# A change to a kernel

A Trainium2 kernel in Tile. Each change is traced through the code before it is run; then its result is given, and at the end why.

## The inputs

From the reference program:

~~~python
D_MODEL = 1024
BATCH = 1
SEQ = 1024
DEPTH = 2
N_MIXERS = 2
D_TOK = 3 * D_MODEL // 4
D_MEM = D_MODEL - D_TOK
HG_EXPAND = 128
HG_HEADS = D_TOK // HG_EXPAND
HG_VDIM = D_TOK // HG_HEADS
HG_CHUNK = 64
GM_CHUNK = 128
GM_GROUPS = 6
GM_GDIM = D_TOK // GM_GROUPS
MEM_LEN = 256
MEM_HEADS = 4
MEM_HDIM = D_MEM // MEM_HEADS
D_FF = -(-8 * D_MODEL // (3 * 256)) * 256
N_A = (DEPTH + 1) // 2
N_B = DEPTH // 2
EPS = 1e-6
kernel_name = "hybrid_hgrn2_gmlp_memxattn"
_first_inputs = setup_inputs
_narrow_inputs = setup_inputs
_drawn_inputs = setup_inputs
def setup_inputs(seed: int = 0) -> dict:
    key = jax.random.key(seed)
    ks = jax.random.split(key, 20)
    f32 = jnp.float32
    def nrm(k, shape, s):
        return jax.random.normal(k, shape, f32) * s
    return {
        "x": nrm(ks[0], (BATCH, SEQ, D_MODEL), 1.0),
        "mem": nrm(ks[1], (BATCH, MEM_LEN, D_MODEL), 1.0),
        "mix_norm": 1.0 + nrm(ks[2], (DEPTH, D_MODEL), 0.02),
        "mem_norm": 1.0 + nrm(ks[3], (DEPTH, D_MODEL), 0.02),
        "w_mem_kv": nrm(ks[4], (DEPTH, D_MODEL, 2 * D_MEM), D_MODEL ** -0.5),
        "w_out": nrm(ks[5], (DEPTH, D_TOK + D_MEM, D_MODEL), (D_TOK + D_MEM) ** -0.5),
        "hg_w_in": nrm(ks[6], (N_A, D_MODEL, 4 * D_TOK + D_MEM), D_MODEL ** -0.5),
        "hg_lb": nrm(ks[7], (DEPTH + 1, D_TOK), 0.5),
        "hg_onorm": 1.0 + nrm(ks[8], (N_A, D_TOK), 0.02),
        "gm_w_in": nrm(ks[9], (N_B, D_MODEL, 2 * D_TOK + D_MEM), D_MODEL ** -0.5),
        "gm_ln_g": 1.0 + nrm(ks[10], (N_B, D_TOK), 0.02),
        "gm_ln_b": nrm(ks[11], (N_B, D_TOK), 0.02),
        "gm_ws": nrm(ks[12], (N_B, GM_GROUPS, GM_CHUNK, GM_CHUNK), GM_CHUNK ** -0.5),
        "gm_bs": 1.0 + nrm(ks[13], (N_B, GM_GROUPS, GM_CHUNK), 0.02),
        "ffn_norm": 1.0 + nrm(ks[14], (DEPTH, D_MODEL), 0.02),
        "w_ffn_in": nrm(ks[15], (DEPTH, D_MODEL, 2 * D_FF), D_MODEL ** -0.5),
        "w_ffn_out": nrm(ks[16], (DEPTH, D_FF, D_MODEL), D_FF ** -0.5),
        "final_norm": 1.0 + nrm(ks[17], (D_MODEL,), 0.02),
    }
def setup_inputs(seed=0):
    import zlib
    import numpy as np
    out = dict(_first_inputs(seed))
    spreads = {}
    factors = {'mem_norm': 8.0,
     'hg_onorm': 5.107,
     'gm_ln_g': 8.0,
     'gm_ln_b': 8.0,
     'gm_bs': 6.528,
     'ffn_norm': 2.962,
     'final_norm': 2.87}
    for name, (base, spread) in spreads.items():
        noise = np.random.default_rng([zlib.crc32(name.encode()), seed]).standard_normal(out[name].shape)
        drawn = base * np.exp(spread * noise) if base else spread * noise
        out[name] = __import__('jax').numpy.asarray(drawn.astype(out[name].dtype))
    for name, factor in factors.items():
        out[name] = (out[name] * factor).astype(out[name].dtype)
    return out
def setup_inputs(seed=0):
    out = dict(_narrow_inputs(seed))
    wider = {'gm_ln_g': 8.31, 'gm_ln_b': 8.3, 'gm_bs': 6.9, 'final_norm': 3.23}
    for name, times in wider.items():
        mean = out[name].mean()
        out[name] = (mean + times * (out[name] - mean)).astype(out[name].dtype)
    return out
def setup_inputs(seed=0):
    import zlib
    import numpy as np
    out = dict(_drawn_inputs(seed))
    spreads = {}
    factors = {}
    for name, (base, spread) in spreads.items():
        noise = np.random.default_rng([zlib.crc32(name.encode()), seed]).standard_normal(out[name].shape)
        drawn = base * np.exp(spread * noise) if base else spread * noise
        out[name] = __import__('jax').numpy.asarray(drawn.astype(out[name].dtype))
    for name, factor in factors.items():
        out[name] = (out[name] * factor).astype(out[name].dtype)
    return out
~~~

## The kernel

This version passes the check below.

~~~python
from contextlib import ExitStack
import numpy as np
import concourse.bass as bass
import concourse.tile as tile
from concourse import mybir
from concourse._compat import with_exitstack
F32 = mybir.dt.float32
F32R = mybir.dt.float32r
U8 = mybir.dt.uint8
AF = mybir.ActivationFunctionType
ALU = mybir.AluOpType
AX = mybir.AxisListType
P = 128
D = 1024
S = 1024
HALF = 512
KB = D // P
D_TOK = 768
D_MEM = 256
HEADS = 6
M = 256
F_BLOCKS = 22
D_FF = F_BLOCKS * P
EPS = 1e-6
LEVELS = 7
MAIN_AHEAD = 2
LN_EXP_SET = 6
MEM_TAGS = [
    [("f", 4), ("q", 4)] * 4,
    [("k", 2), ("sc", 2), ("g", 2), ("pts", 2)] * 2,
]
C_MIX, C_MEMN, C_FFN, C_FIN, C_ON, C_LNG, C_LNB, C_LB = 0, 16, 32, 48, 56, 62, 68, 74
N_COLS = 92
U_KV = [0, 4]
U_V0 = 8
U_HEAD = 14
U_QM = [32, 40]
U_V1 = 34
U_U = 42
U_WO = [48, 56]
U_FI = [64, 130]
U_FO = [108, 174]
N_UNITS = 196
@with_exitstack
def trunk(ctx: ExitStack, tc: tile.TileContext, xT, memT, wu, cols, wT, bs, ident_in, out):
    nc = tc.nc
    const = ctx.enter_context(tc.tile_pool(name="const", bufs=1))
    xp = ctx.enter_context(tc.tile_pool(name="xp", bufs=16))
    hp = ctx.enter_context(tc.tile_pool(name="hp", bufs=32))
    wp = ctx.enter_context(tc.tile_pool(name="wp", bufs=1))
    nrm = ctx.enter_context(tc.tile_pool(name="nrm", bufs=2))
    ps_mm = ctx.enter_context(tc.tile_pool(name="ps_mm", bufs=4, space=bass.MemoryType.PSUM))
    ps_sm = ctx.enter_context(tc.tile_pool(name="ps_sm", bufs=4, space=bass.MemoryType.PSUM))
    dram = ctx.enter_context(tc.tile_pool(name="dram", bufs=1, space=bass.MemoryType.DRAM))
    def mm_ps():
        return ps_mm.tile([P, HALF], F32, name="mm", tag="mm")
    def sm_ps():
        return ps_sm.tile([P, HALF], F32, name="sm", tag="sm")
    cl = const.tile([P, N_COLS], F32, name="cl")
    nc.sync.dma_start(out=cl, in_=cols)
    mk = const.tile([P, LEVELS - 1, 256], U8, name="mk")
    ones_d = const.tile([P, P], F32, name="ones_d")
    nc.vector.memset(ones_d, 1.0 / D)
    ones_v = const.tile([P, P], F32, name="ones_v")
    nc.vector.memset(ones_v, 1.0 / P)
    gn = const.tile([P, C_LNG], F32, name="gn")
    nc.vector.tensor_scalar(gn, cl[:, :C_LNG], -0.5, None, op0=ALU.mult)
    def gain(c):
        return gn[:, c : c + 1]
    order = []
    order += [U_QM[0], U_QM[0] + 1, U_V0, U_V0 + 1]
    order += [U_KV[0] + i for i in range(4)] + [U_KV[1] + i for i in range(4)]
    for h in range(HEADS):
        if h in (2, 4):
            order += [U_V0 + h, U_V0 + h + 1]
        order += [U_HEAD + 3 * h, U_HEAD + 3 * h + 1]
    order += [U_HEAD + 3 * h + 2 for h in range(HEADS)]
    order += [U_WO[0] + i for i in range(8)]
    def ffn_order(layer):
        r = []
        for g in range(11):
            u = [U_FI[layer] + 2 * f + i for f in (2 * g, 2 * g + 1) for i in range(2)]
            if g == 0:
                r += u
            elif g < 10:
                r += u[:2] + [U_FO[layer] + 2 * g - 2, U_FO[layer] + 2 * g - 1] + u[2:]
            else:
                r += u + [U_FO[layer] + i for i in range(18, 22)]
        return r
    order += ffn_order(0)
    order += [U_V1 + i for i in range(6)] + [U_QM[1], U_QM[1] + 1] + [U_U + i for i in range(6)]
    order += [U_WO[1] + i for i in range(8)]
    order += ffn_order(1)
    ready = {}
    state = {"n": 0, "fetched": 0}
    raws = {}
    def fetch_unit():
        u = order[state["fetched"]]
        state["fetched"] += 1
        raws[u] = wp.tile([P, 1024], F32, name="raw", tag="raw", bufs=2)
        nc.sync.dma_start(out=raws[u], in_=wu[u])
    def load_unit():
        u = order[state["n"]]
        state["n"] += 1
        if u not in raws:
            fetch_unit()
        raw = raws.pop(u)
        wh = wp.tile([P, 1024], F32R, name="wh", tag="wh", bufs=5)
        nc.scalar.copy(wh, raw)
        wl = wp.tile([P, 1024], F32R, name="wl", tag="wl", bufs=5)
        nc.vector.tensor_tensor(wl, raw, wh.bitcast(F32), op=ALU.subtract)
        ready[u] = (wh, wl)
    def unit(u):
        while u not in ready:
            load_unit()
        for _ in range(MAIN_AHEAD):
            at = order.index(u) + MAIN_AHEAD
            if state["n"] <= at and state["n"] < len(order):
                load_unit()
        return ready[u]
    def split(src, name="h"):
        hi = hp.tile([P, HALF], F32R, name=name, tag="h")
        nc.scalar.copy(hi, src)
        lo = hp.tile([P, HALF], F32R, name=name, tag="h")
        nc.vector.tensor_tensor(lo, src, hi.bitcast(F32), op=ALU.subtract)
        return hi, lo
    def mm3(ps, a, b, first, last):
        (ah, al), (bh, bl) = a, b
        nc.tensor.matmul(ps, ah, bh, start=first, stop=False)
        nc.tensor.matmul(ps, ah, bl, start=False, stop=False)
        nc.tensor.matmul(ps, al, bh, start=False, stop=last)
    def cut(pair, sl):
        return pair[0][:, sl], pair[1][:, sl]
    def fm_unit(u, acts, kbs=range(KB), split_kb=None):
        w = unit(u)
        ps = mm_ps()
        kbs = list(kbs)
        for i, kb in enumerate(kbs):
            mm3(ps, cut(w, slice(kb * P, (kb + 1) * P)), acts[kb], i == 0, i == len(kbs) - 1)
        return ps
    def load_log_tables():
        nc.scalar.add_instruction(
            mybir.InstLoadActFuncSet(name=nc.get_next_instruction_name(), act_func_set_id=LN_EXP_SET, ins=[], outs=[])
        )
    class Sum:
        def __init__(self, adder=None, n=HALF, reload=True):
            self.acc, self.tail, self.adder, self.n, self.reload = None, None, adder or nc.gpsimd, n, reload
        def add(self, src, last=False):
            sq = nrm.tile([P, HALF], F32, name="sq", tag="sq" if self.acc is not None else "acc")[:, : self.n]
            square = nc.scalar.activation(sq, src, AF.Square)
            self.square = square if self.reload else None
            if self.acc is None:
                self.acc = sq
            elif last:
                self.tail = sq
            else:
                self.adder.tensor_tensor(self.acc, self.acc, sq, op=ALU.add)
        def rstd(self):
            ps = sm_ps()[:, : self.n]
            nc.tensor.matmul(ps, ones_d, self.acc, start=True, stop=self.tail is None)
            if self.tail is not None:
                nc.tensor.matmul(ps, ones_d, self.tail, start=False, stop=True)
            return rsqrt(ps, self.square, self.n)
    def rsqrt(ps, after, n=HALF):
        r = nrm.tile([P, HALF], F32, name="r", tag="r")[:, :n]
        a = nrm.tile([P, HALF], F32, name="a", tag="a")[:, :n]
        nc.vector.tensor_scalar(a, ps, EPS, None, op0=ALU.add)
        if after is not None:
            with tc.issue_after(after.ins):
                load_log_tables()
        nc.scalar.activation(r, a, AF.Ln)
        nc.scalar.activation(r, r, AF.Exp, scale=-0.5)
        nc.vector.tensor_tensor(a, a, r, op=ALU.mult)
        nc.vector.tensor_tensor(a, a, r, op=ALU.mult)
        nc.vector.scalar_tensor_tensor(r, a, -3.0, r, op0=ALU.add, op1=ALU.mult)
        return r
    def normed(xt, r, col):
        res = []
        for kb in range(KB):
            hf = nrm.tile([P, HALF], F32, name="hf", tag="hf")
            nc.vector.scalar_tensor_tensor(hf, xt[kb], gain(col + kb), r, op0=ALU.mult, op1=ALU.mult)
            res.append(split(hf))
        return res
    load_log_tables()
    xin = [[], []]
    def load_x(half):
        for kb in range(KB):
            t = xp.tile([P, HALF], F32, name="xin", tag="x")
            nc.sync.dma_start(out=t, in_=xT[kb, half])
            xin[half].append(t)
    load_x(0)
    fetch_unit()
    fetch_unit()
    load_x(1)
    ident = const.tile([P, P], F32, name="ident")
    nc.sync.dma_start(out=ident, in_=ident_in)
    acts = [None, None]
    def norm_in(half):
        s = Sum(nc.gpsimd if half else nc.vector, reload=False)
        for kb in range(KB):
            s.add(xin[half][kb])
        acts[half] = normed(xin[half], s.rstd(), C_MIX)
    norm_in(0)
    def together(*chains):
        chains = list(chains)
        while chains:
            chains = [c for c in chains if next(c, chains) is not chains]
    def attention(layer, pool, qm, b, half, into):
        both = [[], []]
        for tp in range(2):
            for j in range(2):
                hd = slice(j * 64, j * 64 + 64)
                ps = sm_ps()
                for i in range(2):
                    t = 2 * tp + i
                    nc.tensor.matmul(
                        ps[:, i * M : (i + 1) * M], qm[hd, t * P : (t + 1) * P], kT[layer][hd, b, :], start=True, stop=True
                    )
                st = pool.tile([P, 8], F32, name="st", tag="st", bufs=4)
                nc.vector.tensor_reduce(st[:, 0:2], ps.rearrange("p (i m) -> p i m", i=2), axis=AX.X, op=ALU.max)
                nc.vector.tensor_scalar(st[:, 2:4], st[:, 0:2], -0.125, None, op0=ALU.mult)
                pr = pool.tile([P, 2, M], F32, name="pr", tag="pr", bufs=4)
                for i in range(2):
                    nc.scalar.activation(
                        pr[:, i, :], ps[:, i * M : (i + 1) * M], AF.Exp, bias=st[:, 2 + i : 3 + i], scale=0.125,
                        accum_out=st[:, 4 + i : 5 + i],
                    )
                nc.vector.reciprocal(st[:, 6:8], st[:, 4:6])
                for i in range(2):
                    nc.vector.tensor_scalar(pr[:, i, :], pr[:, i, :], st[:, 6 + i : 7 + i], None, op0=ALU.mult)
                both[j].append(pr)
                yield
        po = sm_ps()
        for mb in range(2):
            for j in range(2):
                pt = sm_ps()
                for t in range(4):
                    nc.tensor.transpose(
                        pt[:, t * P : (t + 1) * P], both[j][t // 2][:, t % 2, mb * P : (mb + 1) * P], ident
                    )
                pts = pool.tile([P, HALF], F32, name="pts", tag="pts", bufs=2)
                nc.scalar.copy(pts, pt)
                nc.tensor.matmul(
                    po[j * 64 : j * 64 + 64, :], vm[layer][:, mb, b * P + j * 64 : b * P + j * 64 + 64], pts,
                    start=(mb == 0), stop=(mb == 1),
                )
                yield
        o = xp.tile([P, HALF], F32, name="mo", tag="x")
        nc.scalar.copy(o, po)
        into[half][6 + b] = o
    def out_proj(layer, heads, x_old, k_order):
        hs = [[None] * KB, [None] * KB]
        for half in range(2):
            for kb in k_order:
                hs[half][kb] = split(heads[half][kb])
        xn = [[None] * KB, [None] * KB]
        sums = [Sum(), Sum()]
        acts = [None, None]
        LAG = 3
        seq = [(i, 0) for i in range(LAG)]
        for i in range(KB):
            seq.append((i, 1))
            if i + LAG < KB:
                seq.append((i + LAG, 0))
        a_last = seq.index((KB - 1, 0))
        for n, (d, half) in enumerate(seq):
            t = xp.tile([P, HALF], F32, name="xn", tag="x")
            tc.keep_in_program_order(nc.sync.dma_start(out=t, in_=x_old[d, half]))
            ps = fm_unit(U_WO[layer] + d, hs[half], k_order)
            nc.vector.tensor_tensor(t, ps, t, op=ALU.add)
            xn[half][d] = t
            sums[half].add(t)
            if n == a_last or n == len(seq) - 1:
                acts[half] = normed(xn[half], sums[half].rstd(), C_FFN + layer * KB)
        return xn, acts
    def ffn(layer, pool, xn, acts, done):
        hid = {}
        def f_in(f, half):
            pg = fm_unit(U_FI[layer] + 2 * f, acts[half])
            pu = fm_unit(U_FI[layer] + 2 * f + 1, acts[half])
            sg = nrm.tile([P, HALF], F32, name="sq", tag="sq")
            nc.scalar.activation(sg, pg, AF.Silu)
            hf = nrm.tile([P, HALF], F32, name="hf", tag="hf")
            nc.vector.tensor_tensor(hf, pu, sg, op=ALU.mult)
            hi = pool.tile([P, HALF], F32R, name="hh", tag="hid", bufs=16)
            nc.scalar.copy(hi, hf)
            lo = pool.tile([P, HALF], F32R, name="hl", tag="hid", bufs=16)
            nc.vector.tensor_tensor(lo, hf, hi.bitcast(F32), op=ALU.subtract)
            hid[f, half] = (hi, lo)
        def f_out(g, half, last=None):
            ws = [unit(U_FO[layer] + f) for f in (2 * g, 2 * g + 1)]
            for d in range(KB):
                ps = mm_ps()
                for i in range(2):
                    mm3(ps, cut(ws[i], slice(d * P, (d + 1) * P)), hid[2 * g + i, half], i == 0, i == 1)
                nc.vector.tensor_tensor(xn[half][d], ps, xn[half][d], op=ALU.add)
                if last is not None:
                    last.add(xn[half][d])
        for g in range(11):
            if g == 0:
                for half in range(2):
                    for f in range(2):
                        f_in(f, half)
                continue
            for half in range(2):
                f_in(2 * g, half)
            if g < 10:
                for half in range(2):
                    f_out(g - 1, half)
            for half in range(2):
                f_in(2 * g + 1, half)
        for half in range(2):
            s = Sum()
            f_out(9, half)
            f_out(10, half, s)
            done(half, s.rstd())
    lb = const.tile([P, HEADS], F32, name="lb")
    oml = const.tile([P, HEADS], F32, name="oml")
    lt = const.tile([P, 24], F32, name="lt")
    l3 = cl[:, C_LB : C_LB + 18].rearrange("p (r h) -> p r h", r=3)
    nc.vector.tensor_tensor(lt[:, :6], l3[:, 0], l3[:, 1], op=ALU.max)
    nc.vector.tensor_tensor(lt[:, :6], lt[:, :6], l3[:, 2], op=ALU.max)
    le = lt[:, 6:24].rearrange("p (r h) -> p r h", r=3)
    for i in range(3):
        nc.vector.tensor_tensor(le[:, i], l3[:, i], lt[:, :6], op=ALU.subtract)
    nc.scalar.activation(lt[:, 6:24], lt[:, 6:24], AF.Exp)
    nc.vector.tensor_tensor(lt[:, :6], le[:, 0], le[:, 1], op=ALU.add)
    nc.vector.tensor_tensor(lt[:, :6], lt[:, :6], le[:, 2], op=ALU.add)
    nc.vector.reciprocal(lt[:, :6], lt[:, :6])
    nc.vector.tensor_tensor(lb, le[:, 0], lt[:, :6], op=ALU.mult)
    nc.vector.tensor_scalar(oml, lb, -1.0, 1.0, op0=ALU.mult, op1=ALU.add)
    heads = [[None] * KB, [None] * KB]
    with tc.tile_pool(name="m0", bufs=1) as mp:
        vt = {}
        def v_pair(pair, halves=(0, 1)):
            ws = [unit(U_V0 + 2 * pair), unit(U_V0 + 2 * pair + 1)]
            for half in halves:
                tiles = [xp.tile([P, HALF], F32, name="v", tag="x") for _ in range(2)]
                for t in range(4):
                    ps = mm_ps()
                    for kb in range(KB):
                        mm3(
                            ps[:, :256], cut(acts[half][kb], slice(t * P, (t + 1) * P)),
                            cut(ws[kb // 4], slice((kb % 4) * 256, (kb % 4 + 1) * 256)), kb == 0, kb == KB - 1,
                        )
                    for j in range(2):
                        nc.scalar.copy(tiles[j][:, t * P : (t + 1) * P], ps[:, j * P : (j + 1) * P])
                for j in range(2):
                    vt[2 * pair + j, half] = tiles[j]
        qm = {}
        for half in range(2):
            for b in range(2):
                ps = fm_unit(U_QM[0] + b, acts[half])
                t = xp.tile([P, HALF], F32, name="qm", tag="x")
                nc.scalar.copy(t, ps)
                qm[b, half] = t
            if half == 0:
                norm_in(1)
                mt = []
                msum = Sum(reload=False)
                for i in range(4):
                    t = xp.tile([P, HALF], F32, name="memt", tag="x")
                    nc.sync.dma_start(out=t, in_=memT[i])
                    mt.append(t)
                    msum.add(t)
                mps = sm_ps()
                nc.tensor.matmul(mps[:, :M], ones_d, msum.acc[:, :M], start=True, stop=False)
                nc.tensor.matmul(mps[:, :M], ones_d, msum.acc[:, M:], start=False, stop=True)
                mr = rsqrt(mps[:, :M], msum.square, M)
            v_pair(0, [half])
        kT, vm = [], []
        for layer in range(2):
            mh = []
            for i in range(4):
                hf = nrm.tile([P, HALF], F32, name="hf", tag="hf")
                for j in range(2):
                    sl = slice(j * M, (j + 1) * M)
                    nc.vector.scalar_tensor_tensor(
                        hf[:, sl], mt[i][:, sl], gain(C_MEMN + layer * KB + 2 * i + j), mr, op0=ALU.mult, op1=ALU.mult
                    )
                pair = [
                    mp.tile([P, HALF], F32R, name="mh", tag=MEM_TAGS[layer][2 * i + j][0], bufs=MEM_TAGS[layer][2 * i + j][1])
                    for j in range(2)
                ]
                nc.scalar.copy(pair[0], hf)
                nc.vector.tensor_tensor(pair[1], hf, pair[0].bitcast(F32), op=ALU.subtract)
                mh.append(pair)
            def macts(kb, c0, n):
                return cut(mh[kb // 2], slice((kb % 2) * M + c0, (kb % 2) * M + c0 + n))
            kt = const.tile([P, 2, M], F32, name=f"kt{layer}")
            for b in range(2):
                w = unit(U_KV[layer] + b)
                ps = mm_ps()
                for kb in range(KB):
                    mm3(ps[:, :M], cut(w, slice(kb * P, (kb + 1) * P)), macts(kb, 0, M), kb == 0, kb == KB - 1)
                nc.vector.tensor_copy(kt[:, b, :], ps[:, :M])
            v = const.tile([P, 2, M], F32, name=f"vm{layer}")
            ws = [unit(U_KV[layer] + 2), unit(U_KV[layer] + 3)]
            for b in range(2):
                ps = mm_ps()
                for kb in range(KB):
                    mm3(
                        ps[:, :M], macts(kb, b * P, P), cut(ws[kb // 4], slice((kb % 4) * M, (kb % 4 + 1) * M)),
                        kb == 0, kb == KB - 1,
                    )
                nc.vector.tensor_copy(v[:, b, :], ps[:, :M])
            kT.append(kt)
            vm.append(v)
        for l in range(LEVELS - 1):
            n = 1 << l
            t = mp.tile([P, HALF], F32, name="mkf", tag="pr", bufs=4)[:, :256]
            v = t.rearrange("p (c b n) -> p c b n", c=4, n=n)
            tc.keep_in_program_order(nc.gpsimd.memset(t, 1.0))
            for base, step, sgn in ((0, -2 * n, 1), (n - 1, 2 * n, -1)):
                nc.gpsimd.affine_select(
                    out=v, in_=v, pattern=[[0, 4], [step, 64 // n], [0, n]], compare_op=ALU.is_ge, fill=0.0,
                    base=base, channel_multiplier=sgn,
                )
            nc.gpsimd.tensor_copy(mk[:, l, :], t)
        pre = {}
        def head_in(h):
            fs, qs = [], []
            for half in range(2):
                ps = fm_unit(U_HEAD + 3 * h, acts[half])
                f = mp.tile([P, HALF], F32, name="f", tag="f", bufs=4)
                nc.scalar.activation(f, ps, AF.Sigmoid)
                nc.vector.tensor_scalar(f, f, oml[:, h : h + 1], lb[:, h : h + 1], op0=ALU.mult, op1=ALU.add)
                fs.append(f)
            for half in range(2):
                ps = fm_unit(U_HEAD + 3 * h + 1, acts[half])
                q = mp.tile([P, HALF], F32, name="q", tag="q", bufs=4)
                nc.scalar.copy(q, ps)
                qs.append(q)
            pre[h] = (fs, qs)
        def gate(h):
            for half in range(2):
                ps = fm_unit(U_HEAD + 3 * h + 2, acts[half])
                g = mp.tile([P, HALF], F32, name="g", tag="g", bufs=2)
                nc.scalar.activation(g, ps, AF.Sigmoid)
                nc.vector.tensor_tensor(g, ps, g, op=ALU.mult)
                nc.vector.tensor_tensor(heads[half][h], heads[half][h], g, op=ALU.mult)
        st = {}
        def head_mix(h, half):
            f, q = (x[half] for x in pre[h])
            v = vt[h, half]
            k = mp.tile([P, HALF], F32, name="k", tag="k", bufs=2)
            nc.vector.tensor_scalar(k, f, -1.0, 1.0, op0=ALU.mult, op1=ALU.add)
            ps = sm_ps()
            for c in range(4):
                cs = slice(c * P, (c + 1) * P)
                nc.tensor.matmul(ps[:, cs], k[:, cs], q[:, cs], start=True, stop=True)
            sc = mp.tile([P, HALF], F32, name="sc", tag="sc", bufs=2)
            nc.vector.tensor_tensor(
                sc.rearrange("p (c t) -> p c t", c=4), ps.rearrange("p (c t) -> p c t", c=4),
                ident.unsqueeze(1).broadcast_to([P, 4, P]), op=ALU.mult,
            )
            qd = q
            nc.vector.tensor_tensor(qd, q, f, op=ALU.mult)
            yield
            tot = f
            for l in range(LEVELS):
                n = 1 << l
                ps = sm_ps()
                top = l == LEVELS - 1
                for c in range(4):
                    cs = slice(c * P, c * P + (64 if top else P))
                    nc.tensor.matmul(
                        ps[: 64 if top else P, c * 64 : (c + 1) * 64], k[:, cs],
                        qd[:, c * P : (c + 1) * P].rearrange("p (b u n) -> p b u n", u=2, n=n)[:, :, 1, :],
                        start=True, stop=True,
                    )
                to = sc.rearrange("p (b u n) -> p b u n", u=2, n=n)[:, :, 1, :]
                found = ps[:, :256].rearrange("p (b n) -> p b n", n=n)
                if top:
                    nc.scalar.copy(to[:64], found[:64])
                else:
                    nc.vector.copy_predicated(to, mk[:, l, :].rearrange("p (b n) -> p b n", n=n), found)
                nb = HALF // (2 * n)
                pair = tot[:, : 2 * nb].rearrange("p (b u) -> p b u", u=2)
                for dst, u in ((qd, 1), (k, 0)):
                    view = dst.rearrange("p (b u n) -> p b u n", u=2, n=n)[:, :, u, :]
                    nc.vector.tensor_tensor(
                        view, view, pair[:, :, 1 - u : 2 - u].broadcast_to([P, nb, n]), op=ALU.mult
                    )
                new = mp.tile([P, nb], F32, name=f"tot{l}", tag=f"tot{l}", bufs=2)
                nc.vector.tensor_tensor(new, pair[:, :, 0], pair[:, :, 1], op=ALU.mult)
                tot = new
                yield
            ps = sm_ps()
            for c in range(4):
                cs = slice(c * P, (c + 1) * P)
                nc.tensor.transpose(ps[:, cs], k[:, cs], ident)
            kt = f
            nc.scalar.copy(kt, ps)
            yield
            pu = sm_ps()
            yield
            for c in range(4):
                cs = slice(c * P, (c + 1) * P)
                nc.tensor.matmul(pu[:, cs], kt[:, cs], v[:, cs], start=True, stop=True)
            po = sm_ps()
            s = st.get(h)
            for c in range(4):
                cs = slice(c * P, (c + 1) * P)
                if s is not None:
                    nc.tensor.matmul(po[:, cs], s, qd[:, cs], start=True, stop=False)
                nc.tensor.matmul(po[:, cs], v[:, cs], sc[:, cs], start=s is None, stop=True)
                new = mp.tile([P, P], F32, name="s", tag="s", bufs=4)
                if s is None:
                    nc.vector.tensor_copy(new, pu[:, cs])
                else:
                    nc.vector.scalar_tensor_tensor(
                        new, s, tot[:, c : c + 1], pu[:, cs], op0=ALU.mult, op1=ALU.add
                    )
                s = new
            st[h] = s
            yield
            sq = nrm.tile([P, HALF], F32, name="sq", tag="sq")
            square = nc.scalar.activation(sq, po, AF.Square)
            pm = sm_ps()
            nc.tensor.matmul(pm, ones_v, sq, start=True, stop=True)
            r = rsqrt(pm, square)
            o = v
            nc.vector.scalar_tensor_tensor(o, po, gain(C_ON + h), r, op0=ALU.mult, op1=ALU.mult)
            heads[half][h] = o
        for h in range(HEADS):
            if h in (2, 4):
                v_pair(h // 2)
            head_in(h)
            chains = [head_mix(h, 0), head_mix(h, 1)]
            if h < 4:
                chains.append(attention(0, mp, qm[h // 2, h % 2], h // 2, h % 2, heads))
            together(*chains)
        for h in range(HEADS):
            gate(h)
    xs = dram.tile([KB, 2, P, HALF], F32, name="xs")
    xn, acts = out_proj(0, heads, xT, [6, 7, 0, 1, 2, 3, 4, 5])
    nxt = [None, None]
    def to_layer1(half, r):
        for d in range(KB):
            nc.sync.dma_start(out=xs[d, half], in_=xn[half][d])
        nxt[half] = normed(xn[half], r, C_MIX + KB)
    with tc.tile_pool(name="f0", bufs=1) as fp:
        ffn(0, fp, xn, acts, to_layer1)
    acts = nxt
    heads = [[None] * KB, [None] * KB]
    with tc.tile_pool(name="m1", bufs=1) as mp:
        wt = mp.tile([P, HEADS, P], F32, name="wt")
        nc.sync.dma_start(out=wt, in_=wT)
        tri = nrm.tile([P, HALF], F32, name="tri", tag="acc")[:, :P]
        nc.gpsimd.memset(tri, 1.0)
        nc.gpsimd.affine_select(
            out=tri, in_=tri, pattern=[[1, P]], compare_op=ALU.is_ge, fill=0.0, base=0, channel_multiplier=-1
        )
        nc.vector.tensor_tensor(wt, wt, tri.unsqueeze(1).broadcast_to([P, HEADS, P]), op=ALU.mult)
        bg = mp.tile([P, HEADS, P], F32, name="bg")
        nc.sync.dma_start(out=bg.rearrange("p g t -> p (g t)"), in_=bs.partition_broadcast(P))
        lb128 = mp.tile([P, HEADS], F32, name="lb128")
        nc.vector.tensor_scalar(lb128, cl[:, C_LNB : C_LNB + 6], float(P), None, op0=ALU.mult)
        for i in range(2):
            ps = sm_ps()
            nc.tensor.matmul(ps[:, :384], ones_v, wt[:, 3 * i : 3 * i + 3, :], start=True, stop=True)
            for j in range(3):
                g = 3 * i + j
                nc.vector.scalar_tensor_tensor(
                    bg[:, g, :], ps[:, j * P : (j + 1) * P], lb128[:, g : g + 1], bg[:, g, :], op0=ALU.mult, op1=ALU.add
                )
        vz = [[mp.tile([P, D_TOK], F32, name="vz", tag="vz", bufs=8) for _ in range(4)] for _ in range(2)]
        bn = nrm.tile([P, HALF], F32, name="bn", tag="acc")[:, :144].rearrange("p (t c s) -> p t c s", c=3, s=6)
        for c, half in ((0, 0), (1, 0), (0, 1), (1, 1), (2, 0), (2, 1)):
            ws = [unit(U_V1 + 2 * c), unit(U_V1 + 2 * c + 1)]
            for t in range(4):
                ps = mm_ps()
                for kb in range(KB):
                    mm3(
                        ps[:, :256], cut(acts[half][kb], slice(t * P, (t + 1) * P)),
                        cut(ws[kb // 4], slice((kb % 4) * 256, (kb % 4 + 1) * 256)), kb == 0, kb == KB - 1,
                    )
                dst = vz[half][t][:, c * 256 : (c + 1) * 256]
                nc.scalar.activation(dst, ps[:, :256], AF.Gelu)
                nc.vector.bn_stats(bn[:, half * 4 + t, c, :], dst)
        qm = {}
        for b in range(2):
            for half in range(2):
                ps = fm_unit(U_QM[1] + b, acts[half])
                t = xp.tile([P, HALF], F32, name="qm", tag="x")
                nc.scalar.copy(t, ps)
                qm[b, half] = t
        mv = mp.tile([P, 8, 2], F32, name="mv")
        for t in range(8):
            nc.vector.bn_aggr(mv[:, t, :], bn[:, t].rearrange("p c s -> p (c s)"))
        va = mp.tile([P, 8], F32, name="va")
        vr = mp.tile([P, 8], F32, name="vr")
        nc.vector.tensor_scalar(va, mv[:, :, 1], EPS, None, op0=ALU.add)
        nc.scalar.activation(vr, va, AF.Ln)
        nc.scalar.activation(vr, vr, AF.Exp, scale=-0.5)
        nc.vector.tensor_tensor(va, va, vr, op=ALU.mult)
        nc.vector.tensor_tensor(va, va, vr, op=ALU.mult)
        nc.vector.tensor_scalar(va, va, -0.5, 1.5, op0=ALU.mult, op1=ALU.add)
        nc.vector.tensor_tensor(vr, vr, va, op=ALU.mult)
        sv = [[None] * HEADS, [None] * HEADS]
        for half in range(2):
            for t in range(4):
                n = half * 4 + t
                nc.vector.tensor_scalar(
                    vz[half][t], vz[half][t], mv[:, n, 0:1], vr[:, n : n + 1], op0=ALU.subtract, op1=ALU.mult
                )
            for g in range(HEADS):
                ps = sm_ps()
                for t in range(4):
                    nc.tensor.matmul(
                        ps[:, t * P : (t + 1) * P], vz[half][t][:, g * P : (g + 1) * P], wt[:, g, :],
                        start=True, stop=True,
                    )
                o = xp.tile([P, HALF], F32, name="sv", tag="x")
                nc.vector.scalar_tensor_tensor(
                    o.rearrange("p (n t) -> p n t", n=4), ps.rearrange("p (n t) -> p n t", n=4),
                    cl[:, C_LNG + g : C_LNG + g + 1], bg[:, g, :].unsqueeze(1).broadcast_to([P, 4, P]),
                    op0=ALU.mult, op1=ALU.add,
                )
                sv[half][g] = o
        for g in range(HEADS):
            for half in range(2):
                ps = fm_unit(U_U + g, acts[half])
                u = nrm.tile([P, HALF], F32, name="sq", tag="sq")
                nc.scalar.activation(u, ps, AF.Gelu)
                nc.vector.tensor_tensor(sv[half][g], sv[half][g], u, op=ALU.mult)
                heads[half][g] = sv[half][g]
            if g < 4:
                together(attention(1, mp, qm[g // 2, g % 2], g // 2, g % 2, heads))
    xn, acts = out_proj(1, heads, xs, [6, 7, 0, 1, 2, 3, 4, 5])
    def final(half, r):
        for d in range(KB):
            o = nrm.tile([P, HALF], F32, name="hf", tag="hf")
            nc.vector.scalar_tensor_tensor(o, xn[half][d], gain(C_FIN + d), r, op0=ALU.mult, op1=ALU.mult)
            nc.sync.dma_start(out=out[d, half], in_=o)
    with tc.tile_pool(name="f1", bufs=1) as fp:
        ffn(1, fp, xn, acts, final)
def _cols_unit(w, c0):
    return w[:, c0 : c0 + P].reshape(KB, P, P).transpose(1, 0, 2).reshape(P, 1024)
def _moving_units(w, c0):
    a = w[:, c0 : c0 + 256].reshape(2, 4, P, 256).transpose(0, 2, 1, 3)
    return [a[0].reshape(P, 1024), a[1].reshape(P, 1024)]
def _pack(v):
    f = {k: np.asarray(a) for k, a in v.items()}
    units = []
    for i in range(2):
        w = f["w_mem_kv"][i]
        units += [_cols_unit(w, 0), _cols_unit(w, P)] + _moving_units(w, D_MEM)
    w = f["hg_w_in"][0]
    for p in range(3):
        units += _moving_units(w, 2 * D_TOK + 256 * p)
    for h in range(HEADS):
        for part in (1, 0, 3):
            units.append(_cols_unit(w, part * D_TOK + h * P))
    units += [_cols_unit(w, 4 * D_TOK), _cols_unit(w, 4 * D_TOK + P)]
    w = f["gm_w_in"][0]
    for p in range(3):
        units += _moving_units(w, D_TOK + 256 * p)
    units += [_cols_unit(w, 2 * D_TOK), _cols_unit(w, 2 * D_TOK + P)]
    units += [_cols_unit(w, g * P) for g in range(HEADS)]
    for i in range(2):
        units += [_cols_unit(f["w_out"][i], d * P) for d in range(KB)]
    for i in range(2):
        w = f["w_ffn_in"][i]
        for j in range(F_BLOCKS):
            units += [_cols_unit(w, j * P), _cols_unit(w, D_FF + j * P)]
        units += [f["w_ffn_out"][i][j * P : (j + 1) * P] for j in range(F_BLOCKS)]
    assert len(units) == N_UNITS
    def col(a):
        return a.reshape(-1, P).T
    cols = np.concatenate(
        [col(f[n]) for n in ("mix_norm", "mem_norm", "ffn_norm", "final_norm", "hg_onorm", "gm_ln_g", "gm_ln_b", "hg_lb")],
        axis=1,
    )
    return {
        "xT": f["x"][0].T.reshape(KB, P, 2, HALF).transpose(0, 2, 1, 3),
        "memT": f["mem"][0].T.reshape(4, 2, P, M).transpose(0, 2, 1, 3).reshape(4, P, HALF),
        "wu": np.stack(units),
        "cols": cols,
        "wT": f["gm_ws"][0].transpose(2, 0, 1),
        "bs": f["gm_bs"].reshape(-1),
        "ident": np.eye(P, dtype=np.float32),
    }
def kernel(**inputs):
    import concourse.bacc as _bacc
    from concourse.bass_utils import run_bass_kernel_spmd as _run
    nc = _bacc.Bacc("TRN2", target_bir_lowering=False, num_devices=1, dynamic_dma_scratch_size=1024)
    arrays, args = {}, []
    for name, a in _pack(inputs).items():
        a = np.ascontiguousarray(a)
        arrays[f"in_{name}_dram"] = a
        args.append(nc.dram_tensor(f"in_{name}_dram", a.shape, mybir.dt.from_np(a.dtype), kind="ExternalInput").ap())
    args.append(nc.dram_tensor("out_0_dram", (KB, 2, P, HALF), F32, kind="ExternalOutput").ap())
    with tile.TileContext(nc) as tc:
        trunk(tc, *args)
    r = _run(nc, [arrays], core_ids=[0])
    got = r.results[0]["out_0_dram"]
    return got.transpose(1, 3, 0, 2).reshape(1, S, D)
~~~

## The check

Each version is built for the chip and then run in the instruction-level simulator with its race detector on. The run must end, and the outputs must be finite and agree with the reference within bounds. A version can fail by a data race, a semaphore race, a deadlock, NaN or inf, wrong values, a read of memory that it has not written, or a refusal by the build. The simulator fills memory that was never written with NaN and refuses most reads of bytes that still belong to an earlier tile. Tile gives a tile its slot at its first write; tiles of one tag take their slots in the order in which the code first writes them, while other ready work may be reordered; a deadlock over slots is found when the kernel is built.

## Change 1, to the kernel above

~~~diff
--- before.py
+++ after.py
@@ -143,10 +143,14 @@
             mybir.InstLoadActFuncSet(name=nc.get_next_instruction_name(), act_func_set_id=LN_EXP_SET, ins=[], outs=[])
         )
     class Sum:
-        def __init__(self, adder=None, n=HALF, reload=True):
+        def __init__(self, adder=None, n=HALF, reload=True, pool=nrm, tag="sq"):
             self.acc, self.tail, self.adder, self.n, self.reload = None, None, adder or nc.gpsimd, n, reload
+            self.pool, self.tag = pool, tag
         def add(self, src, last=False):
-            sq = nrm.tile([P, HALF], F32, name="sq", tag="sq" if self.acc is not None else "acc")[:, : self.n]
+            if self.acc is None:
+                sq = nrm.tile([P, HALF], F32, name="acc", tag="acc")[:, : self.n]
+            else:
+                sq = self.pool.tile([P, HALF], F32, name="sq", tag=self.tag)[:, : self.n]
             square = nc.scalar.activation(sq, src, AF.Square)
             self.square = square if self.reload else None
             if self.acc is None:
@@ -196,7 +200,7 @@
     nc.sync.dma_start(out=ident, in_=ident_in)
     acts = [None, None]
     def norm_in(half):
-        s = Sum(nc.gpsimd if half else nc.vector, reload=False)
+        s = Sum(nc.gpsimd, reload=False, pool=hp, tag="h") if half else Sum(nc.vector, reload=False)
         for kb in range(KB):
             s.add(xin[half][kb])
         acts[half] = normed(xin[half], s.rstd(), C_MIX)
@@ -357,7 +361,7 @@
             if half == 0:
                 norm_in(1)
                 mt = []
-                msum = Sum(reload=False)
+                msum = Sum(reload=False, pool=hp, tag="h")
                 for i in range(4):
                     t = xp.tile([P, HALF], F32, name="memt", tag="x")
                     nc.sync.dma_start(out=t, in_=memT[i])
~~~

### Trace

1. The hunks.
- Hunk 1: `Sum` gains `pool` and `tag`. The first `add` still takes `nrm` tag "acc". Later `sq` tiles come from `self.pool` with `self.tag`, default `nrm`/"sq".
- Hunk 2: `norm_in(1)` puts its 7 later squares ([128,512] F32) in `hp`, tag "h" (32 slots). `norm_in(0)` is unchanged.
- Hunk 3: `msum` puts its 3 later squares in `hp`, tag "h".
- No PSUM bank, semaphore or index changes.

2. Default callers. `Sum()` in `out_proj` and `ffn`, and `Sum(nc.vector, reload=False)`, get "acc" first and `nrm`/"sq" afterwards. Only the tile name of the first changes, and the tag is given explicitly, so the slots are the same.

3. Space and legality. Tag "h" holds `hp.tile([P, HALF], F32R, ...)`, 512 × 4 = 2048 bytes per partition. The new tile is [P, HALF] F32, also 2048 bytes, so the tag does not grow. `bufs` is not passed, as in `split`, so 32 applies. The writer is `nc.scalar.activation(sq, src, AF.Square)` into SBUF. The reader is `self.adder.tensor_tensor(self.acc, self.acc, sq, op=ALU.add)` on GpSimd, with SBUF operands only. The Trainium skill, "GPSIMD Engine Reference", bars only PSUM for that engine. Do F32 and F32R tiles under one tag clash? Each tile is a separate object with its own dtype, and the squares never feed a matmul as F32R. The printed `MEM_TAGS` mixing shows such sharing builds: `mh` is F32R under "f" and "q", and `f` is F32 under "f".

4. Written before read. `[:, : self.n]` with n = 512 is the whole tile. The Square writes all 128 × 512 elements, and the add reads that same `sq`. `last` is never passed in these sums, so `tail` stays None and `rstd` reads only `acc`. For `msum` the matmuls read `msum.acc[:, :M]` and `msum.acc[:, M:]`, still the "acc" tile. The arithmetic is identical.

5. Slot count in "h", in order of first write.
- `norm_in(0)` → `normed` → 8 `split` calls: 16 tiles (`acts[0]`), held until `gate` and `out_proj`. 16 are free.
- `norm_in(1)`: kb=0 takes "acc". kb=1 takes the 17th slot, kb=4 the 20th, kb=7 the 23rd. Each is freed after its GpSimd add, which needs only `acc` and the Square.
- `normed(xin[1], ...)` needs `s.rstd()`, which reads `acc` after the 7th add. All 7 squares are therefore released before the first split.
- 16 splits for `acts[1]`: 16 + 16 = 32 of 32 slots held.
- `msum.add`: i=0 takes "acc", and i=1 asks for a 33rd "h" tile. In code order it follows the splits of `acts[1]`, because `norm_in(1)` precedes `msum = Sum(...)`.

6. Can the `msum` square take a slot before the splits fill the tag? Its data (`memT[1]`) would be ready early. But tiles of one tag are first written in code order, so its first write comes after the last `lo` of `acts[1]`. At that point all 32 slots are held, and one must be released first.

7. What releases an `acts` tile? Its last reader. `acts[half]` is read by `fm_unit(U_HEAD + 3 * h + 2, acts[half])` in `gate(h)`. For h=5 this reads every kb, hi and lo, of each half, so no tile of the 32 is freed before `gate(5)`.

8. Does `gate(5)`'s matmul depend on `msum`? The chain runs as follows.
- The matmul needs unit `U_HEAD + 17` in tags "wh"/"wl", with `bufs=5`, filled in `order`.
- `order` places `U_KV[0] + i` and `U_KV[1] + i` at positions 4 to 11, before all head and gate units.
- A KV unit's slot is released only after its `mm3(..., macts(kb, 0, M), ...)`.
- `macts` reads `mh`, built from `scalar_tensor_tensor(hf[:, sl], mt[i][:, sl], gain(...), mr, ...)`.
- `mr = rsqrt(mps[:, :M], ...)` needs `msum.acc` after the adds of i=1,2,3.

With `mr` missing, positions 4 to 8 fill all five "wh" slots and position 9 never loads, so the gate unit never arrives.

9. The cycle. The `msum` square for i=1 needs an "h" slot. That slot needs the `gate(5)` matmuls. Those need a "wh" slot behind the KV units, which need `mr`, which needs that square. No other tile under "h" exists to be released in between.

10. Weighing. Hunks 1 and 2 close: 23 of 32 slots at most, freed before the splits. Hunk 3 yields a slot cycle on every schedule that keeps first-write order within tag "h". No race, unwritten read or value change was found ahead of it. The forecast is a deadlock over slots, found at build.

Verdict before the run: it deadlocks (chance of passing: 6 in 100).

### Result

The version deadlocked.

~~~text
DeadlockException: Deadlock detected!
Tile sq_385 (needed by I-386, InstActivation from kernel.py::154) is waiting for a slot of tag 'h' of pool 'hp' (bufs=32); all of that tag's slots are held by h_161, h_163, h_167, h_169, h_173, h_175, h_179, h_181, h_185, h_187, h_191, h_193, h_197, h_199, h_203, h_205, h_333, h_335, h_339, h_341, h_345, h_347, h_351, h_353, h_357, h_359, h_363, h_365, h_369, h_371, h_375, h_377.
Tile wh_797 (needed by I-798, InstTensorCopy from kernel.py::109) is waiting for a slot of tag 'wh' (without tag= or offset=, a tile's tag is its name) of pool 'wp' (bufs=5); all of that tag's slots are held by wh_411, wh_417, wh_726, wh_758, wh_791.
Tile raw_914 (needed by I-915, InstDMACopy from kernel.py::101) is waiting for a slot of tag 'raw' (without tag= or offset=, a tile's tag is its name) of pool 'wp' (bufs=2); all of that tag's slots are held by raw_795, raw_882.
If the tiles on a line above must be live at the same time, raise bufs= for their tag or give some of them another tag.
  line 699, in kernel: with tile.TileContext(nc) as tc:
~~~

## Trying a fix

Steps 5 to 9 found this fault: `sq_385` is the `msum` square asking for a 33rd tile of tag 'h' (bufs=32), held by `h_161` to `h_377`, while `wh_797` and `raw_914` wait in the weight tags. The `msum` squares must precede the `acts[1]` splits.

~~~diff
--- before.py
+++ after.py
@@ -360,5 +360,4 @@
                 qm[b, half] = t
             if half == 0:
-                norm_in(1)
                 mt = []
                 msum = Sum(reload=False, pool=hp, tag="h")
@@ -368,4 +367,5 @@
                     mt.append(t)
                     msum.add(t)
+                norm_in(1)
                 mps = sm_ps()
                 nc.tensor.matmul(mps[:, :M], ones_d, msum.acc[:, :M], start=True, stop=False)
~~~

With `norm_in(1)` after the loop, the three `msum` squares join 16 held tiles of "h", and each is freed by an add that needs no split of `acts[1]`. Then come seven squares and 16 splits. Tag "acc" must hold `msum.acc` and the second norm's sum together: two tiles in two slots, the first norm's already used up. The orders of "x", "r" and "a" stay the same. A hidden cycle elsewhere is the remaining, small risk. Chance of passing: 92 in 100.

The patched version passed the check.

By the code, the first writes in "h" are now three `msum` squares, then seven of `norm_in(1)`, so at most 26 "h" tiles are live before the `acts[1]` splits. The passing run agrees that no cycle is left. It was not run on a chip. The cycle is cured and all three hunks stay, but those seven squares now queue behind the `memT` squares. "must precede" is too strict: it holds only while the squares share tag "h" and its 32 slots with `acts`. With the squares in `nrm` tag "sq", the printed kernel passes in the old order.

## Why change 1 failed

The deciding rule comes from the check's statement of Tile: tiles of one tag are first written in code order, so a ready square cannot run ahead of the splits written before it. Before the change the squares sat in `nrm` tag "sq", where no `acts` tile is held and each square is freed by its add. Their slots never depended on `gate(5)`.

On a chip. The build stops while the instructions are being ordered, so no program exists and nothing reaches a chip.

The trace in hindsight. The trace reached the real cause, decided by steps 5 to 9. Step 8's "positions 4 to 8" fits the five held "wh" tiles.

Step 5 has one false phrase and one loose one. "Held until `gate` and `out_proj`": `out_proj` never reads these tiles, and `gate(5)` is the last reader, as step 7 says. "A 33rd "h" tile" counts live tiles: in code order it is the 40th (16 + 7 + 16 + 1).

Step 3 inferred from `MEM_TAGS` that F32 and F32R may share a tag. The patched version keeps F32 squares under "h" and passes, which settles this for the build and simulator. Step 8 gives `macts(kb, 0, M)` as the read of every KV unit, which is false for the third and fourth unit of each layer: they are multiplied with `macts(kb, b * P, P)`, which reads `mh` as well, so the chain stands. The passing run showed no second fault.

To carry over. When a change moves a scratch tile into an existing pool tag, count the tiles of that tag still live at that point in code order against `bufs`. If the tag is full, follow the last reader of the holders back through the data it reads and through other limited tags, such as the weight slots, to see whether it needs the new tile.
